# A change to a kernel

A Trainium2 kernel in raw Bass. Each change is traced through the code before it is run; then its result is given, and at the end why.

## The inputs

From the reference program:

~~~python
D_MODEL = 1024
BATCH = 1
SEQ = 256
DEPTH = 2
CHUNK = 64
N_A_LAYERS = DEPTH // 2
N_B_LAYERS = DEPTH - N_A_LAYERS
EPS = 1e-6
MA_HEADS = 8
MA_QK = 64
MA_V = D_MODEL // MA_HEADS
MA_CONV = 4
MA_QK_COLS = 2 * MA_HEADS * MA_QK
MA_PROJ = MA_QK_COLS + 2 * D_MODEL + 2 * MA_HEADS
SB_HEADS = 16
SB_DIM = D_MODEL // SB_HEADS
SB_BLOCK = 128
PEER_HEADS = 8
PEER_NKEYS = 128
PEER_EXPERTS = PEER_NKEYS * PEER_NKEYS
PEER_QDIM = 256
PEER_TOPK = 16
PEER_BLOCK = 128
PLE_DIM = 256
N_MIXERS = 2
D_FF = 2816
FFN_HALF = 0.5
MLA_HEADS = 16
MLA_Q_RANK = 512
MLA_KV_RANK = 256
MLA_NOPE = 64
MLA_ROPE = 32
MLA_V = 64
ROPE_THETA = 10000.0
FOX_HEADS = 16
FOX_HEAD_DIM = 64
Q_BLOCK = 128
N_MLA_LAYERS = (DEPTH + N_MIXERS - 1) // N_MIXERS
N_FOX_LAYERS = DEPTH // N_MIXERS
_drawn_inputs = setup_inputs
def setup_inputs(seed=0):
    out = dict(first_inputs(seed))
    for name, value in second_inputs(seed + 1).items():
        if name != "x":
            out[name + "_2"] = value
    return out
def setup_inputs(seed=0):
    import zlib
    import numpy as np
    out = dict(_drawn_inputs(seed))
    spreads = {}
    factors = {'ada_b': 3.315,
     'norm_mix_g': 6.409,
     'norm_ffn_g': 4.495,
     'ma_hnorm_g': 7.991,
     'kv_ada_b': 8.0,
     'kv_norm_g': 8.0,
     'k_norm_g': 8.0,
     'sb_q_norm_g': 8.0,
     'mla_g_q_lat_2': 3.612,
     'mla_g_qn_2': 3.76,
     'mla_g_kn_2': 3.477,
     'fox_g_qn_2': 3.949,
     'fox_g_kn_2': 3.056,
     'g_ple_2': 5.648}
    for name, (base, spread) in spreads.items():
        noise = np.random.default_rng([zlib.crc32(name.encode()), seed]).standard_normal(out[name].shape)
        drawn = base * np.exp(spread * noise) if base else spread * noise
        out[name] = __import__('jax').numpy.asarray(drawn.astype(out[name].dtype))
    for name, factor in factors.items():
        out[name] = (out[name] * factor).astype(out[name].dtype)
    return out
~~~

## The kernel

This version passes the check below. Parts that the changes do not touch are left out, as marked.

~~~python
import math
from contextlib import ExitStack
import numpy as np
import concourse.bass as bass
from concourse import mybir
F32 = mybir.dt.float32
F32R = mybir.dt.float32r
I32 = mybir.dt.int32
U32 = mybir.dt.uint32
ALU = mybir.AluOpType
ACT = mybir.ActivationFunctionType
AX = mybir.AxisListType
P = 128
S = 256
NT = S // P
D = 1024
KD = D // P
TW = 512
EPS = 1e-6
HUGE = 3.0e38
MH, MQK, MV = 8, 64, 128
SH, SD = 16, 64
PH, PK, PTOP = 8, 128, 16
PSLOTS = PH * PTOP
FF = 2816
FB = FF // P
AH = 16
MLA_Q, MLA_KV, NOPE, ROPE, AV = 512, 256, 64, 32, 64
MLA_D = NOPE + ROPE
FOX_D = 64
HG = 4
RING = 6
# ... lines 33 to 38 stand in the diff
def build(nc, d):
    ctx = ExitStack()
    with ctx:
        def sb(name, shape, dt=F32):
            return ctx.enter_context(nc.sbuf_tensor("sb_" + name, shape, dt))
        def sem(name):
            return ctx.enter_context(nc.semaphore(name))
        X = sb("x", [P, NT, D])
        H = sb("h", [P, NT, D])
        xt_at = nc.sbuf_base
        XT = (sb("xT_hi", [P, KD, S], F32R), sb("xT_lo", [P, KD, S], F32R))
        XTF = nc.alloc_sbuf_tensor_at("sb_xT_whole", [P, 2 * KD * S], F32, offset=xt_at)
        MOD = sb("mod", [P, 6 * D])
        GAIN = sb("gain", [P, 2, D])
# ... lines 53 to 57 left out
        WHF = nc.alloc_sbuf_tensor_at("sb_w_hi_whole", [P, RING * UNIT], F32, offset=wh_at)
# ... lines 59 to 63 left out
        ident = sb("ident", [P, P])
        ones = sb("ones", [P, P])
        after = sb("after", [P, P])
        before = sb("before", [P, P])
        upto = sb("upto", [P, P])
        causal = sb("causal", [P, S])
        zrow = sb("zrow", [P, TW])
        iota16 = sb("iota16", [P, 16])
        eps = sb("eps", [P, 1])
# ... lines 73 to 76 left out
        unread = sb("unread", [P, 1])
        small = sb("small", [P, 256])
# ... lines 79 to 84 stand in the diff
        arena_at = nc.sbuf_base
        A = sb("arena", [P, ARENA])
        AR = nc.alloc_sbuf_tensor_at("sb_arena_r", [P, ARENA], F32R, offset=arena_at)
        PS = ctx.enter_context(nc.psum_tensor("ps", [P, 8, TW], F32))
        def part(start, *shape, of=None):
            n = int(np.prod(shape))
            assert start + n <= ARENA, (start, shape)
            v = (A if of is None else of)[:, start:start + n]
            if len(shape) == 2:
                v = v.rearrange("p (a b) -> p a b", b=shape[1])
            elif len(shape) == 3:
                v = v.rearrange("p (a b c) -> p a b c", b=shape[1], c=shape[2])
            elif len(shape) == 4:
                v = v.rearrange("p (a b c e) -> p a b c e", b=shape[1], c=shape[2], e=shape[3])
            return v
# ... lines 100 to 107 left out
        STAGES = []
        def stage(kind, **kw):
            kw["kind"] = kind
            kw["n"] = len(STAGES)
            STAGES.append(kw)
        gains = []
        def norm(src, width, gain, shift=None, scale=None, dst=None, ada=()):
            gains.append((gain, width))
            stage("norm", ada=ada, src=src, width=width, gain=len(gains) - 1, shift=shift, scale=scale,
# ... lines 117 to 127 stand in the diff
            return MOD[:, i * D:(i + 1) * D]
        def copy_to(dst, width=TW):
            return lambda t, j: ("copy", dst[:, t, j * width:(j + 1) * width])
# ... lines 131 to 139 stand in the diff
        m_v = part(4096, NT, MH, MV + 1)
# ... lines 141 to 149 stand in the diff
        headnorm(MH, MV, (m_h, "ma_hnorm_g", 1.0), times=m_o, ada=(26, 27))
# ... lines 151 to 153 left out
        stage("linearT", weights="peer_w_q0", tiles=4, dst=(part(0, 16, S, of=AR), part(4096, 16, S, of=AR)))
# ... lines 155 to 159 left out
        stage("weave", loads=loads * NT, gain=len(gains))
# ... lines 161 to 185 stand in the diff
        turn([(lambda t, h: a_q[:, t, h * MLA_D:(h + 1) * MLA_D], AH, MLA_D, a_qT),
# ... lines 187 to 190 left out
        linear("mla_w_o", KD, 2, TW, residual(None))
# ... lines 192 to 201 stand in the diff
              (lambda t, h: f_z[:, t, D + h * FOX_D:D + (h + 1) * FOX_D], AH, FOX_D, f_kT)], decay=True)
# ... lines 203 to 208 left out
        stage_done = sem("stage_done")
# ... lines 210 to 216 left out
        w_loaded = [sem(f"w_loaded{q}") for q in range(RING)]
        unit_used = sem("unit_used")
        hi_ready = sem("hi_ready")
        lo_ready = sem("lo_ready")
        names = ["bank_ready", "bank_free0", "bank_free1", "rms_ready", "h_ready", "sq_ready", "sum_ready", "scaled_ready",
                 "turned", "turned_taken0", "turned_taken1",
                 "gates_in", "log_in", "log_out", "scan_ready", "rowsT_ready", "rows_taken", "floor_ready",
# ... lines 224 to 230 stand in the diff
                 "parts_ready", "whole_ready", "whole_taken", "claimed", "mixed",
# ... lines 232 to 235 left out
        SEM = {n: sem(n) for n in names}
        row_loaded = [sem(f"row_loaded{q}") for q in range(ROWS)]
# ... lines 238 to 245 left out
        def own_counts(st):
            k = st["kind"]
            c = {}
# ... lines 249 to 255 stand in the diff
            elif k == "gates":
# ... lines 257 to 280 left out
            elif k == "softmax":
                n = AH // HG
# ... lines 283 to 289 stand in the diff
        base = []
        running = {n: 0 for n in names}
        running.update(sines_ready=1)
        units_before = 0
        norms_before = 0
        split_before = 0
        for st in STAGES:
# ... lines 297 to 300 left out
            st["units"] = {"linear": st.get("tiles", 0) * st.get("kc", 0) // 2,
                           "linearT": st.get("tiles", 0) * KD // 2, "gates": st.get("groups", 0), "subkeys": 1,
                           "ffn": 3 * FB}.get(st["kind"], 0)
# ... lines 304 to 308 left out
        for st, after_ in zip(STAGES, STAGES[1:] + [{}]):
# ... lines 310 to 315 stand in the diff
            return w // 4, w // 2 % 2, w % 2
# ... lines 317 to 333 left out
            last(1)
# ... lines 335 to 344 stand in the diff
            def more(*shape):
# ... lines 346 to 387 left out
        w_query = WHF[:, 1024:2048].rearrange("p (a b) -> p a b", b=TW)
# ... lines 389 to 394 stand in the diff
# ... lines 395 to 408 left out
        fx = small[0:16, :]
# ... lines 410 to 420 left out
        f_gate = part(0, 2, S)
        f_raw = part(2 * S, 2, S)
# ... lines 423 to 428 left out
# ... lines 429 to 434 stand in the diff
            if isinstance(q, int) and q < st.get("split_before", 0):
                return
            upper_part(act, st, q, turn)
        def upper_part(act, st, q, turn=0):
            pos, n = st["unit0"] + q, st["floats"]
            act.wait_ge(w_loaded[pos % RING], (turn + pos // RING + 1) * 16)
            nc.scalar.activation(WH[:, pos % RING, 0:n], W[:, pos % RING, 0:n], ACT.Copy).then_inc(hi_ready, 1)
        def split_lo(dve, st, q, turn=0):
# ... lines 443 to 445 left out
        def lower_part(eng, e, st, q, turn=0):
            pos, n = st["unit0"] + q, st["floats"]
            eng.wait_ge(hi_ready, st["split0"] + q + 1 + turn * RING)
            e.tensor_tensor(WL[:, pos % RING, 0:n], W[:, pos % RING, 0:n],
                            WH[:, pos % RING, 0:n].bitcast(F32), ALU.subtract).then_inc(lo_ready, 1)
        block = ctx.enter_context(nc.Block())
        @block.sync
        def _(sp):
# ... lines 454 to 459 left out
            for st in STAGES:
# ... lines 461 to 468 left out
                for n, (name, idx, floats) in enumerate(st.get("loads", ())):
                    sp.wait_ge(unit_used, pos + n + 1)
                    sp.dma_start(W[:, (pos + n) % RING, 0:floats], d[name][idx]
                                 ).then_inc(w_loaded[(pos + n) % RING], 16)
                for n, c in enumerate(st.get("ada", ())):
                    for u in range(KD // 2):
                        pos = st["ada0"] + 4 * n + u
                        sp.wait_ge(unit_used, pos + 1)
# ... lines 477 to 483 stand in the diff
        def _(pool):
# ... lines 485 to 537 left out
            for st in STAGES:
# ... lines 539 to 545 left out
# ... lines 546 to 552 stand in the diff
# ... lines 553 to 561 left out
        def _(pe):
# ... lines 563 to 573 left out
            def moving(st, q, turn, lhs, kc, width, halves, free):
                per = kc // 2
# ... lines 576 to 596 stand in the diff
                if n >= len(pairs):
                    pe.wait_ge(SEM["parts_ready"], at(st, "parts_ready", n - len(pairs) + 1))
# ... lines 599 to 629 left out
                for j in range(st["tiles"]):
# ... lines 631 to 687 left out
            def norm(st):
                dst = st["dst"]
                if st["ada"]:
                    modulations(st)
                else:
                    keep_warm(12)
                transposes(st, [(lambda t, c: dst(t)[:, c * P:(c + 1) * P], st["width"] // P, P, XT)])
                if not st["ada"]:
                    keep_warm(4)
# ... lines 697 to 726 left out
            def subkeys(st):
                keep_warm(8)
                w = [x[:, 0:2 * PK].rearrange("p (k n) -> p k n", n=PK) for x in unit_of(st, 0)]
                for t in range(NT):
                    for b in range(16):
# ... lines 732 to 734 left out
                        if b % 4 == 3:
                            ins.then_inc(unit_used if t * 4 + b // 4 == 7 else SEM["bank_ready"], 1)
# ... lines 737 to 742 stand in the diff
                            tr(PS[:, 2, 0:P], EXPERTF[:, t, :], ident[:, :]).then_inc(SEM["list_turned"], 1)
                        return
                    if k == 0:
                        pe.wait_ge(SEM["weights_ready"], w // 2 + 1)
                        tr(PS[:, 2, P:2 * P], WEIGHTS[:, t, :], ident[:, :]).then_inc(SEM["weights_turned"], 1)
# ... lines 748 to 881 left out
            def softmax(st):
# ... lines 883 to 897 left out
                for g in range(AH // HG):
# ... lines 899 to 912 left out
                    for h in range(HG):
# ... lines 914 to 917 left out
                        mm(o(1), probT[:, late:late + P], v(0, hh), start=True, stop=False)
# ... lines 919 to 930 stand in the diff
                        ins.then_inc(unit_used, 1)
                def down(q, f, turn, lap):
                    pe.wait_ge(SEM["hidden_ready"], at(st, "hidden_ready", f + 1) + lap)
                    w = unit_of(st, q, turn)
                    for t in range(NT):
                        for n, (x, c) in enumerate(PASSES):
                            for half in range(2):
                                ins = mm(PS[:, 4 + 2 * t + half, :], f_hidden[x][:, f % 2, t * P:(t + 1) * P],
                                         w[c][:, half * TW:(half + 1) * TW], start=False, stop=False,
# ... lines 940 to 945 stand in the diff
# ... lines 946 to 948 left out
                down(3 * FB - 1, FB - 1, 0, 0)
# ... lines 950 to 963 stand in the diff
            def load_gain(n):
                name, width = gains[n]
                act.dma_start(GAIN[:, n % 2, 0:width], d[name].partition_broadcast(P)).then_inc(gain_loaded[n % 2], 16)
# ... lines 967 to 970 left out
            act.dma_start(bias16[:, :], d["fox_b_f"]).then_inc(inputs_loaded, 16)
# ... lines 972 to 976 left out
# ... lines 977 to 982 stand in the diff
                    act.dma_start(st["fetch"][1], d[st["fetch"][0]]).then_inc(fetched, 16)
                for q in range(per):
                    split_hi(act, st, q)
# ... lines 986 to 991 stand in the diff
                            if t == 0:
# ... lines 993 to 1003 stand in the diff
                    split_hi(act, st, q)
                for j in range(st["tiles"]):
# ... lines 1006 to 1021 left out
            def gates(st):
# ... lines 1023 to 1026 left out
                if st["groups"] == 2:
# ... lines 1028 to 1032 left out
                    act.wait_ge(SEM["rowsT_ready"], at(st, "rowsT_ready", 1))
# ... lines 1034 to 1040 stand in the diff
                n = 0
# ... lines 1042 to 1060 left out
            def norm(st):
                if st["gain"] + 1 < len(gains):
                    load_gain(st["gain"] + 1)
                if st["n"] == 1:
                    act.wait_ge(inputs_loaded, 16 * 5)
                w = st["width"]
                for t in range(NT):
                    f(st["dst"](t), st["src"](t), ACT.Square, accum_out=ss[:, t:t + 1])
                    act.drain()
                    f(rms[:, t:t + 1], ss[:, t:t + 1], ACT.Sqrt, scale=1.0 / w, bias=eps[:, 0:1]
                      ).then_inc(SEM["rms_ready"], 1)
                modulations(st)
                split_ahead(st)
                taken(st, [(None, w // P, P, XT)])
# ... lines 1075 to 1146 left out
            def weave(st):
                def pick_exp(b, n):
                    act.wait_ge(SEM["top_shifted"], at(st, "top_shifted", n + 1))
# ... lines 1150 to 1155 stand in the diff
                    if w == 1 and k == 2:
                        pick_exp(PICK_SECOND, 0)
                def chain(t):
                    turns, cols, units = 16 * t, 12 * t, st["unit0"] + len(st["loads"]) // NT * t
# ... lines 1160 to 1269 left out
            def softmax(st):
                probs, probT = soft_bufs(st)
                load_table(ACT.Exp)
                for g in range(AH // HG):
# ... lines 1274 to 1282 left out
                    for n in (0, 2):
                        act.wait_ge(SEM["probsT_ready"], at(st, "probsT_ready", 3 * g + n + 1))
                        f(probT[:, n * TW:(n + 1) * TW], PS[:, 3 + n, :], ACT.Copy).then_inc(SEM["probsT_taken0"], 1)
# ... lines 1286 to 1300 stand in the diff
                enter(act, st)
# ... lines 1302 to 1306 left out
                if st["kind"] in ("weave", "ffn", "softmax", "mlstm") or \
# ... lines 1308 to 1319 stand in the diff
                    split_lo(dve, st, q)
# ... lines 1321 to 1326 stand in the diff
                            if t == 0:
# ... lines 1328 to 1345 stand in the diff
                    split_lo(dve, st, q)
                for j in range(st["tiles"]):
# ... lines 1348 to 1369 left out
            def gates(st):
                for g in range(st["groups"]):
                    split_lo(dve, st, g)
                if st["groups"] == 2:
# ... lines 1374 to 1380 left out
                    dve.drain().then_inc(SEM["scan_ready"], 1)
# ... lines 1382 to 1387 stand in the diff
# ... lines 1388 to 1406 left out
            def norm(st):
                w, n = st["width"], st["gain"]
                gain_wait(st)
                g = GAIN[:, n % 2, 0:w]
                if st["scale"] is not None:
                    tt(g, g, st["scale"], ALU.mult)
                for t in range(NT):
                    dve.wait_ge(SEM["rms_ready"], at(st, "rms_ready", t + 1))
                    v.reciprocal(rs[:, t:t + 1], rms[:, t:t + 1])
                    dve.drain()
                    ins = stt(st["dst"](t), st["src"](t), rs[:, t:t + 1], g, ALU.mult, ALU.mult)
                    if st["shift"] is not None:
                        dve.drain()
                        ins = tt(st["dst"](t), st["dst"](t), st["shift"], ALU.add)
                    ins.then_inc(SEM["h_ready"], 1)
                if st["shift"] is not None:
                    dve.drain()
                taken(st, [(None, w // P, P, XT)])
# ... lines 1425 to 1644 left out
                    def norm(n, shift, scale):
                        g = gain_of(n, D)
                        tt(g, g, scale, ALU.mult)
                        if n != 1:
                            dve.wait_ge(SEM["norm_root"], 2 * t + (n > 0) + 1)
                            v.reciprocal(rs[:, ROOT:ROOT + 1], rms[:, ROOT:ROOT + 1])
                        dve.drain()
                        stt(h, x, rs[:, ROOT:ROOT + 1], g, ALU.mult, ALU.mult).then_inc(SEM["gain_used"], 1)
                        dve.drain()
                        tt(h, h, shift, ALU.add).then_inc(SEM["normed"], 1)
# ... lines 1655 to 1821 left out
# ... lines 1822 to 1839 stand in the diff
            for st in STAGES:
# ... lines 1841 to 1847 stand in the diff
    a = {k: np.asarray(v) for k, v in inputs.items()}
    def tiles(w, width):
# ... lines 1850 to 1888 left out
    t["ma_w_vo"] = tiles(w[:, D:3 * D], TW)
# ... lines 1890 to 1901 left out
    t["mla_w_in"] = tiles(a["mla_w_in_2"][0], 400)
    t["mla_g_q_lat"] = a["mla_g_q_lat_2"][0]
    t["mla_w_uq"] = tiles(a["mla_w_uq_2"][0], TW)
    t["mla_g_kv_lat"] = a["mla_g_kv_lat_2"][0]
    t["mla_w_ukv"] = tiles(a["mla_w_ukv_2"][0], TW)
# ... lines 1907 to 1910 left out
    t["fox_w_in"] = tiles(w[:, :3 * D], TW)
# ... lines 1912 to 1929 left out
~~~

## The check

Each version is built for the chip and then run in the instruction-level simulator with its race detector on. The run must end, and the outputs must be finite and agree with the reference within bounds. A version can fail by a data race, a semaphore race, a deadlock, NaN or inf, wrong values, a read of memory that it has not written, or a refusal by the build. The simulator fills memory that was never written with NaN and refuses most reads of bytes that still belong to an earlier tile. The race detector takes semaphore waits and drains, with what follows from them, as order. Queue order serves between TensorE's matmuls and transposes, except in the row-tile case below; on another engine it does not order a compute instruction's write after an earlier compute instruction's read, whatever the distance. It also counts as data races, when nothing orders them, two engines on one PSUM bank and 32-partition quadrant, reads included; two matmuls from different row tiles of one tiling mode into one bank and quadrant; and two Pool instructions in which different Q7 cores both read or both write the same 16 partitions, the cores being counted from each operand's start partition. A wait on an engine's compute instruction covers its earlier compute instructions. Most reads of SBUF or PSUM bytes last written under another tensor's name are refused, padding included.

## Change 1, to the kernel above

~~~diff
--- before.py
+++ after.py
@@ -33,6 +33,7 @@
 UNIT = 2 * TW
 PAIRS = 3
 AHEAD = 1
+EARLY = 3
 ROWS = 12
 TICK = 4
 TICKS = PSLOTS // TICK
@@ -79,6 +80,11 @@
         bias8 = sb("bias8", [16, 2])
         bias16 = sb("bias16", [16, 1])
         posi = sb("posi", [P, NT], I32)
+        rs_row = sb("rs_row", [P, S])
+        gain_cols = sb("gain_cols", [P, 70])
+        tok_sum = sb("tok_sum", [P, 6])
+        tok_rms = sb("tok_rms", [P, 6])
+        tok_rs = sb("tok_rs", [P, 6])
         rope_int = sb("rope_int", [P, NT * ROPE // 2], I32)
         r_freq_own = sb("rope_freq", [P, ROPE // 2])
         ARENA = 18432
@@ -117,11 +123,20 @@
                   dst=dst or (lambda t: H[:, t, 0:width]))
         def turn(jobs, decay=False, fetched=0):
             stage("turn", jobs=jobs, decay=decay, fetched=fetched)
-        def linear(name, kc, tiles, width, out, fetch=None):
-            stage("linear", weights=name, kc=kc, tiles=tiles, width=width, out=out, fetch=fetch)
+        def linear(name, kc, tiles, width, out, fetch=None, root=None, xt=0, soft=False):
+            stage("linear", weights=name, kc=kc, tiles=tiles, width=width, out=out, fetch=fetch, root=root, xt=xt,
+                  soft=soft)
         def headnorm(heads, hd, *sides, times=None, ada=()):
             stage("headnorm", heads=heads, hd=hd, sides=sides, gain=len(gains), times=times, ada=ada)
             gains.extend((gain, heads * hd if times is not None else hd) for _, gain, _ in sides)
+        column_gains = []
+        def prep(*parts_, soft=True, row=False, pairs=None):
+            parts_ = [dict(src=src, chunks=chunks, gain=sum(n for _, n in column_gains[:k]), xt=xt, root=root)
+                      for src, chunks, gain, xt, root in parts_
+                      for k in [len(column_gains)] for _ in [column_gains.append((gain, chunks))]]
+            stage("prep", parts=parts_, soft=soft, row=row)
+        def model_prep(gain, soft=True, row=False):
+            prep((lambda t: X[:, t, :], KD, gain, 0, 0), soft=soft, row=row)
         def model_norm(gain, shift=None, scale=None, ada=()):
             norm(lambda t: X[:, t, :], D, gain, shift, scale, ada=ada)
         def mod(i):
@@ -131,9 +146,9 @@
         def residual(gate):
             return lambda t, j: ("residual", X[:, t, j * TW:(j + 1) * TW],
                                  None if gate is None else gate[:, j * TW:(j + 1) * TW])
-        def ffn(name, gain):
-            model_norm(gain)
-            stage("ffn", weights=name)
+        def ffn(name, gain, soft=True):
+            model_prep(gain, soft=soft, row=True)
+            stage("ffn", weights=name, soft=True)
         stage("ada", ada=range(0, 4))
         model_norm("norm_mix_g0", mod(0), mod(1), ada=(4, 5))
         m_qk, m_conv = part(0, 8, S), part(2048, 8, S)
@@ -141,9 +156,8 @@
         m_o = part(6160, NT, D)
         m_h = part(8208, NT, D)
         stage("linearT", weights="ma_w_qk", tiles=2, dst=m_qk)
-        stage("linear", weights="ma_w_vo", kc=KD, tiles=4, width=TW,
-              out=lambda t, j: ("copy by ACT", m_v[:, t, 4 * j:4 * j + 4, 0:MV]) if j < 2
-              else ("sigmoid", m_o[:, t, (j - 2) * TW:(j - 1) * TW]))
+        linear("ma_w_vo", KD, 4, TW, lambda t, j: ("copy by ACT", m_v[:, t, 4 * j:4 * j + 4, 0:MV]) if j < 2
+               else ("sigmoid", m_o[:, t, (j - 2) * TW:(j - 1) * TW]))
         stage("gates", weights="ma_w_g", groups=2, m=MH, ada=(6, 7, 8))
         stage("conv", ada=(9, 10, 11))
         stage("mlstm", ada=(12, 13, 14, 15, 24, 25))
@@ -161,25 +175,25 @@
         for _ in range(NT):
             gains.extend([("kv_norm_g", D), ("norm_mix_g1", D), ("k_norm_g", SD), ("sb_q_norm_g", SD), ("norm_ffn_g1", D)])
         def embed(i):
-            model_norm(f"g_ple{i}")
+            model_prep(f"g_ple{i}")
             e_g, e_p = part(0, NT, D), part(2048, NT, 256)
             linear(f"ple_gate{i}", KD, 2, TW, lambda t, j: ("sigmoid", e_g[:, t, j * TW:(j + 1) * TW]),
-                   fetch=(f"p{i}", e_p))
+                   fetch=(f"p{i}", e_p), root=0, soft=True)
             turn([(lambda t, k: e_p[:, t, k * P:(k + 1) * P], 2, P, XT)], fetched=i + 1)
             linear(f"ple_proj{i}", 2, 2, TW,
                    lambda t, j: ("residual", X[:, t, j * TW:(j + 1) * TW], e_g[:, t, j * TW:(j + 1) * TW]))
-        ffn("ffn1_0", "g_ffn1_0")
-        model_norm("g_mix_0")
+        ffn("ffn1_0", "g_ffn1_0", soft=False)
+        model_prep("g_mix_0")
         a_z = part(0, NT, 800)
         a_kv = MOD[:, 0:NT * 2 * D].rearrange("p (t n) -> p t n", t=NT)
         a_q = part(1600, NT, AH * MLA_D)
         a_k = part(4672, NT, AH * MLA_D)
         a_qT, a_kT = part(7744, AH, S), part(11840, AH, S)
-        linear("mla_w_in", KD, 2, 400, copy_to(a_z, 400))
-        norm(lambda t: a_z[:, t, 0:MLA_Q], MLA_Q, "mla_g_q_lat")
-        linear("mla_w_uq", MLA_Q // P, 3, TW, copy_to(a_q))
-        norm(lambda t: a_z[:, t, MLA_Q:MLA_Q + MLA_KV], MLA_KV, "mla_g_kv_lat")
-        linear("mla_w_ukv", MLA_KV // P, 4, TW, copy_to(a_kv))
+        linear("mla_w_in", KD, 2, 400, copy_to(a_z, 400), root=0, soft=True)
+        prep((lambda t: a_z[:, t, 0:MLA_Q], MLA_Q // P, "mla_g_q_lat", 0, 1),
+             (lambda t: a_z[:, t, MLA_Q:MLA_Q + MLA_KV], MLA_KV // P, "mla_g_kv_lat", MLA_Q // P, 2), soft=False)
+        linear("mla_w_uq", MLA_Q // P, 3, TW, copy_to(a_q), root=1, soft=True)
+        linear("mla_w_ukv", MLA_KV // P, 4, TW, copy_to(a_kv), root=2, xt=MLA_Q // P)
         stage("mla_keys", z=a_z, kv=a_kv, k=a_k)
         headnorm(AH, MLA_D, (a_q, "mla_g_qn", MLA_D ** -0.5), (a_k, "mla_g_kn", 1.0))
         stage("rope", parts=(a_q, a_k))
@@ -192,10 +206,10 @@
         ffn("ffn2_0", "g_ffn2_0")
         embed(0)
         ffn("ffn1_1", "g_ffn1_1")
-        model_norm("g_mix_1")
+        model_prep("g_mix_1", row=True)
         f_z = part(0, NT, 3 * D)
         f_qT, f_kT = part(6144, AH, S), part(10240, AH, S)
-        linear("fox_w_in", KD, 6, TW, copy_to(f_z))
+        linear("fox_w_in", KD, 6, TW, copy_to(f_z), root=0, soft=True)
         stage("gates", weights="fox_w_g", groups=1, m=AH)
         headnorm(AH, FOX_D, (f_z[:, :, 0:D], "fox_g_qn", FOX_D ** -0.5), (f_z[:, :, D:2 * D], "fox_g_kn", 1.0))
         turn([(lambda t, h: f_z[:, t, h * FOX_D:(h + 1) * FOX_D], AH, FOX_D, f_qT),
@@ -224,7 +238,9 @@
                  "decay_spread", "exponent_ready", "exp_ready", "scores_ready", "scores_taken", "probs_ready", "pv_ready",
                  "pv_taken", "max_ready", "probsT_ready",
                  "probsT_taken0", "probsT_taken1", "conv_ready",
-                 "hidden_silu", "hidden_raw", "hidden_hi", "hidden_ready",
+                 "hidden_gate", "hidden_silu", "hidden_raw",
+                 "x_added", "chunk_turned", "chunk_hi", "chunk_lo", "root_ready", "rs_ready", "diag_ready", "rs_spread",
+                 "row_ready", "gains_turned", "gates_scaled", "hidden_hi", "hidden_ready",
                  "angles_ready", "sines_ready", "top_shifted", "top_exp", "picked",
                  "expert_free", "mix_free", "dots_ready", "gelu_ready", "weights_ready", "list_turned", "listed",
                  "weights_turned", "wide_ready",
@@ -249,7 +265,16 @@
             if k == "ada":
                 return c
             elif k == "linear":
-                c = dict(bank_ready=st["tiles"], bank_free0=st["tiles"], bank_free1=st["tiles"])
+                c = dict(bank_ready=st["tiles"])
+                if st["out"](0, 0)[0] == "residual":
+                    c.update(x_added=2 * st["tiles"])
+                else:
+                    c.update(bank_free0=st["tiles"], bank_free1=st["tiles"])
+            elif k == "prep":
+                n = sum(p["chunks"] for p in st["parts"])
+                c = dict(chunk_turned=n, chunk_hi=n, chunk_lo=n, root_ready=len(st["parts"]), rs_ready=len(st["parts"]))
+                if st["row"]:
+                    c.update(diag_ready=1, rs_spread=1, row_ready=1)
             elif k == "linearT":
                 n = (4 if isinstance(st["dst"], tuple) else 2) * st["tiles"]
                 c = dict(bank_ready=3 * st["tiles"], turned_taken0=n, turned_taken1=n)
@@ -283,7 +308,7 @@
                 c = dict(scores_ready=n, scores_taken=n, max_ready=n, exp_ready=n, probsT_ready=3 * n, probsT_taken0=2 * n,
                          probsT_taken1=n, pv_ready=n, pv_taken=n)
             elif k == "ffn":
-                c = dict(hidden_silu=FB, hidden_raw=FB, hidden_hi=FB, hidden_ready=FB, mixed=1)
+                c = dict(x_added=2 * NT, hidden_gate=FB, hidden_silu=FB, hidden_raw=FB, hidden_hi=FB, hidden_ready=FB, mixed=1)
             elif k == "rope":
                 c = dict(angles_ready=1, sines_ready=1)
             return c
@@ -310,6 +335,22 @@
             st["next"] = after_ if st["kind"] in ("norm", "turn") and after_.get("units") else None
             if st["next"]:
                 after_["split_before"] = min(AHEAD, after_["units"])
+        for n, st in enumerate(STAGES):
+            st["row_of"] = STAGES[n - 1] if n and STAGES[n - 1].get("row") else None
+            after_ffn = n and STAGES[n - 1]["kind"] == "ffn"
+            if st["kind"] == "prep":
+                st["bank0"] = 0 if after_ffn else 4
+                if n and STAGES[n - 1]["kind"] in ("linear", "ffn"):
+                    STAGES[n - 1]["ahead"] = STAGES[n + 1]
+                else:
+                    st["ahead"] = STAGES[n + 1]
+                STAGES[n + 1]["split_before"] = min(EARLY, STAGES[n + 1]["units"])
+                STAGES[n + 1]["chunks"] = st
+            st["pairs"] = [(4, 5), (6, 7), (2, 3)] if n and STAGES[n - 1]["kind"] == "prep" and not STAGES[n - 1]["bank0"] \
+                else [(0, 1), (2, 3), (4, 5)]
+        groups = [0]
+        for st in STAGES[1:]:
+            groups.append(groups[-1] + (not st.get("soft")))
         def at(st, name, n=0):
             return base[st["n"]][name] + n
         def window(w):
@@ -335,10 +376,11 @@
         def spare_banks(st):
             return [(6, 7)] if st["kind"] == "mlstm" else [(4, 5), (6, 7)]
         def enter(eng, st):
-            if st["n"]:
-                eng.wait_ge(stage_done, 4 * st["n"])
-        def leave(eng):
-            eng.drain().then_inc(stage_done, 1)
+            if st["n"] and not st.get("soft"):
+                eng.wait_ge(stage_done, 4 * groups[st["n"]])
+        def leave(eng, st):
+            if st["n"] + 1 == len(STAGES) or not STAGES[st["n"] + 1].get("soft"):
+                eng.drain().then_inc(stage_done, 1)
         QUERY = (part(0, 16, S, of=AR), part(4096, 16, S, of=AR))
         def picking(t, score, cand, hot, rest, h0=0, heads=PH):
             at_ = [0]
@@ -389,6 +431,7 @@
         w_queryT = WHF[:, 2048:4096].rearrange("p (a b) -> p a b", b=P)
         w_score = WHF[:, 0:2048].rearrange("p (a b) -> p a b", b=PK)
         ROOT = 40
+        w_gains = WHF[:, 4096:4224]
         def by_block(x, t):
             return x[:, 0:(t + 1) * TW].rearrange("p (h b s) -> p b h s", b=t + 1, s=P)
         R0 = 10256
@@ -429,6 +472,8 @@
         r_int = rope_int[:, :]
         r_tmp = part(16128, 4 * AH * (ROPE // 2))
         rope_loaded = sem("rope_loaded")
+        gains_loaded = sem("gains_loaded")
+        f_diag = part(17408, NT, P)
         def used(pos, turn=0):
             return RING + pos + 1 + turn * RING
         def split_hi(act, st, q, turn=0):
@@ -477,7 +522,7 @@
                         sp.dma_start(W[:, pos % RING, :],
                                      d["ada_w0"][4 * c + u] if c < 12 else d["ada_w1"][4 * (c - 12) + u]
                                      ).then_inc(w_loaded[pos % RING], 16)
-            sp.wait_ge(stage_done, 4 * len(STAGES))
+            sp.wait_ge(stage_done, 4 * (groups[-1] + 1))
             sp.dma_start(d["out"], X[:, :, :]).then_inc(stored, 16)
             sp.wait_ge(stored, 16)
         @block.gpsimd
@@ -546,7 +591,7 @@
                 elif st.get("next"):
                     for q in range(st["next"]["split_before"]):
                         lower_part(pool, nc.gpsimd, st["next"], q)
-                leave(pool)
+                leave(pool, st)
         def ffn_schedule(eng, unit, hidden):
             for q in range(5):
                 unit(q, 0)
@@ -576,21 +621,45 @@
                 for u in range(per):
                     w = [x[:, 0:2 * width].rearrange("p (k n) -> p k n", n=width)
                          for x in unit_of(st, q * per + u, turn)]
+                    if q == 0:
+                        chunks_ready(st, 2 * u + 2)
                     for t in range(halves):
                         if u == 0 and free is not None:
                             pe.wait_ge(SEM[f"bank_free{t}"], at(st, f"bank_free{t}", q - PAIRS + 1) + free)
                         for k in range(2):
                             for n, (a, b) in enumerate(PASSES):
-                                ins = mm(PS[:, 2 * (q % PAIRS) + t, 0:width], lhs(a, 2 * u + k, t), w[b][:, k, :],
+                                ins = mm(PS[:, st["pairs"][q % PAIRS][t], 0:width], lhs(a, 2 * u + k, t), w[b][:, k, :],
                                          start=u + k + n == 0, stop=u == per - 1 and k == 1 and n == 2)
                         if t == halves - 1:
                             ins.then_inc(unit_used, 1)
                         elif u == per - 1:
                             ins.then_inc(SEM["bank_ready"], 1)
+            def chunks_ready(st, n):
+                if st.get("chunks"):
+                    pe.wait_ge(SEM["chunk_lo"], at(st["chunks"], "chunk_lo", n))
+            def spread_roots(st, bank):
+                if st["row_of"]:
+                    pe.wait_ge(SEM["diag_ready"], at(st["row_of"], "diag_ready", 1))
+                    for t in range(NT):
+                        ins = mm(PS[:, bank, t * P:(t + 1) * P], ones[:, :], f_diag[:, t, :], start=True, stop=True)
+                    ins.then_inc(SEM["rs_spread"], 1)
+            def prep(st):
+                n = 0
+                for p in st["parts"]:
+                    for c in range(p["chunks"]):
+                        if st["soft"]:
+                            pe.wait_ge(SEM["x_added"], at(st, "x_added") - (2 if c < KD // 2 else 0))
+                        for t in range(NT):
+                            ins = tr(PS[:, st["bank0"] + n // 2, n % 2 * S + t * P:n % 2 * S + (t + 1) * P],
+                                     p["src"](t)[:, c * P:(c + 1) * P], ident[:, :])
+                        ins.then_inc(SEM["chunk_turned"], 1)
+                        n += 1
             def linear(st):
                 for j in range(st["tiles"]):
-                    moving(st, j, 0, lambda a, k, t: XT[a][:, k, t * P:(t + 1) * P], st["kc"], st["width"], NT,
+                    moving(st, j, 0, lambda a, k, t: XT[a][:, st["xt"] + k, t * P:(t + 1) * P], st["kc"], st["width"], NT,
                            0 if j >= PAIRS else None)
+                    if j == 0:
+                        spread_roots(st, 0)
             def products(st, n):
                 pairs = spare_banks(st)
                 bank, c = pairs[n % len(pairs)][0], st["ada"][n]
@@ -737,6 +806,9 @@
             def weave(st):
                 def gather(w, k):
                     layer, t, kind = window(w)
+                    if w == 0 and k == 4:
+                        pe.wait_ge(gains_loaded, 16 * len(column_gains))
+                        tr(PS[:, 3, 0:70], w_gains[0:70, :], ident[0:70, 0:70]).then_inc(SEM["gains_turned"], 1)
                     if kind == 0:
                         if k == 20:
                             pe.wait_ge(SEM["picked"], at(st, "picked", (0, 1, 3, 5)[w // 2]))
@@ -919,12 +991,12 @@
                         ins = mm(o(1), probT[:, late + P:late + S], v(1, hh), start=False, stop=True)
                     ins.then_inc(SEM["pv_ready"], 1)
             def ffn(st):
-                for b in range(4):
-                    mm(PS[:, 4 + b, :], zrow[:, 0:P], zrow[:, :], start=True, stop=False, skip_group_check=True)
                 def gate_up(q, f, turn, lap):
                     for a in range(2):
                         w = [x.rearrange("p (k n) -> p k n", n=P) for x in unit_of(st, q + a, turn)]
                         for k in range(KD):
+                            if a == 0 and isinstance(q, int) and q == 0:
+                                chunks_ready(st, k + 1)
                             for n, (x, c) in enumerate(PASSES):
                                 ins = mm(PS[:, f % 2, a * S:(a + 1) * S], w[c][:, k, :], XT[x][:, k, :],
                                          start=k + n == 0, stop=k == KD - 1 and n == 2)
@@ -940,6 +1012,9 @@
                                          skip_group_check=True)
                     ins.then_inc(unit_used, 1)
                 gate_up(0, 0, 0, 0)
+                spread_roots(st, 2)
+                for b in range(4):
+                    mm(PS[:, 4 + b, :], zrow[:, 0:P], zrow[:, :], start=True, stop=False, skip_group_check=True)
                 with pe.Fori(0, (FB - 2) // 2) as i:
                     for b in range(2):
                         gate_up(2 + 3 * b, b + 1, i, i * 2)
@@ -950,14 +1025,14 @@
                 for b in range(4):
                     ins = mm(PS[:, 4 + b, :], zrow[:, 0:P], zrow[:, :], start=False, stop=True, skip_group_check=True)
                 ins.then_inc(SEM["mixed"], 1)
-            parts = dict(ada=ada, topk=modulations, conv=modulations, norm=norm, headnorm=headnorm, linear=linear,
+            parts = dict(prep=prep, ada=ada, topk=modulations, conv=modulations, norm=norm, headnorm=headnorm, linear=linear,
                          linearT=linearT, gates=gates, mlstm=mlstm, turn=turn, subkeys=subkeys, weave=weave,
                          softmax=softmax, ffn=ffn)
             for st in STAGES:
                 enter(pe, st)
                 if st["kind"] in parts:
                     parts[st["kind"]](st)
-                leave(pe)
+                leave(pe, st)
         @block.scalar
         def _(act):
             f = nc.scalar.activation
@@ -977,6 +1052,30 @@
             f(ccol[:, :], ccol[:, :], ACT.Silu).then_inc(SEM["sines_ready"], 1)
             def load_table(func):
                 f(unread[:, :], eps[:, :], func)
+            def ahead(st):
+                if st.get("ahead"):
+                    for q in range(st["ahead"]["split_before"]):
+                        upper_part(act, st["ahead"], q)
+            def prep(st):
+                n = 0
+                for p in st["parts"]:
+                    for c in range(p["chunks"]):
+                        act.wait_ge(SEM["chunk_turned"], at(st, "chunk_turned", n + 1))
+                        f(XT[0][:, p["xt"] + c, :], PS[:, st["bank0"] + n // 2, n % 2 * S:(n % 2 + 1) * S], ACT.Copy,
+                          scale=gain_cols[:, p["gain"] + c:p["gain"] + c + 1]).then_inc(SEM["chunk_hi"], 1)
+                        n += 1
+                ahead(st)
+                for p in st["parts"]:
+                    w, r = p["chunks"] * P, slice(2 * p["root"], 2 * p["root"] + 2)
+                    for t in range(NT):
+                        f(H[:, t, 0:w], p["src"](t), ACT.Square, accum_out=tok_sum[:, r.start + t:r.start + t + 1])
+                    act.drain()
+                    f(tok_rms[:, r], tok_sum[:, r], ACT.Sqrt, scale=1.0 / w, bias=eps[:, 0:1]
+                      ).then_inc(SEM["root_ready"], 1)
+            def roots_spread(st, bank):
+                if st["row_of"]:
+                    act.wait_ge(SEM["rs_spread"], at(st["row_of"], "rs_spread", 1))
+                    f(rs_row[:, :], PS[:, bank, 0:S], ACT.Copy).then_inc(SEM["row_ready"], 1)
             def linear(st):
                 per = st["kc"] // 2
                 if st.get("fetch"):
@@ -986,6 +1085,12 @@
                 for j in range(st["tiles"]):
                     for q in range((j + 1) * per, min((j + 2) * per, st["units"])):
                         split_hi(act, st, q)
+                    if j == st["tiles"] - 1:
+                        ahead(st)
+                    if j == 0:
+                        roots_spread(st, 0)
+                        if st["root"] is not None:
+                            act.wait_ge(SEM["rs_ready"], at(st, "rs_ready"))
                     for t in range(NT):
                         what, dst, *_ = st["out"](t, j)
                         if what in ("sigmoid", "copy by ACT") or (what == "copy" and t == 0):
@@ -993,11 +1098,15 @@
                                 act.wait_ge(SEM["bank_ready"], at(st, "bank_ready", j + 1))
                             else:
                                 act.wait_ge(unit_used, used(st["unit0"] + (j + 1) * per - 1))
-                            src = PS[:, 2 * (j % PAIRS) + t, 0:st["width"]]
+                            src = PS[:, st["pairs"][j % PAIRS][t], 0:st["width"]]
                             if len(dst.shape) == 3:
                                 src = src.rearrange("p (a b) -> p a b", b=dst.shape[2])
-                            f(dst, src, ACT.Sigmoid if what == "sigmoid" else ACT.Copy
-                              ).then_inc(SEM[f"bank_free{t}"], 1)
+                            func = ACT.Sigmoid if what == "sigmoid" else ACT.Copy
+                            if st["root"] is None:
+                                ins = f(dst, src, func)
+                            else:
+                                ins = f(dst, src, func, scale=tok_rs[:, 2 * st["root"] + t:2 * st["root"] + t + 1])
+                            ins.then_inc(SEM[f"bank_free{t}"], 1)
             def linearT(st):
                 parts_ = isinstance(st["dst"], tuple)
                 for q in range(4):
@@ -1034,7 +1143,8 @@
                     f(m_floor, PS[:, 3, 0:NT * MH].rearrange("p (a b) -> p a b", b=MH), ACT.Exp
                       ).then_inc(SEM["floor_ready"], 1)
                 else:
-                    f(fx, PS[0:AH, 0, 0:S], ACT.Identity, bias=bias16[:, 0:1])
+                    act.wait_ge(SEM["gates_scaled"], 1)
+                    f(fx, fx, ACT.Identity, bias=bias16[:, 0:1])
                     act.drain().then_inc(SEM["gates_in"], 1)
                     log_sigmoid_in(AH, fx, f_l, f_e)
             def taken(st, jobs):
@@ -1150,6 +1260,15 @@
                     f(b["best"], b["best"], ACT.Exp).then_inc(SEM["top_exp"], 1)
                 def gather(w, k):
                     layer, t, kind = window(w)
+                    if w == 0 and k == 0:
+                        row = 0
+                        for name, n in column_gains:
+                            act.dma_start(w_gains[row:row + n, :], d[name].rearrange("(k p) -> k p", p=P)
+                                          ).then_inc(gains_loaded, 16)
+                            row += n
+                    if w == 0 and k == 4:
+                        act.wait_ge(SEM["gains_turned"], 1)
+                        f(gain_cols[:, :], PS[:, 3, 0:70], ACT.Copy)
                     if kind and k == 0:
                         act.wait_ge(SEM["dots_ready"], w // 2 + 1)
                         f(GELU[:, t, :], DOTS[:, t, :], ACT.Gelu).then_inc(SEM["gelu_ready"], 1)
@@ -1286,15 +1405,18 @@
             def ffn(st):
                 def hidden(fb, i):
                     b = fb % 2
-                    act.wait_ge(unit_used, used(st["unit0"] + (1 if fb == 0 else 3 * fb), i))
-                    f(f_gate[:, b, :], PS[:, b, 0:S], ACT.Silu).then_inc(SEM["hidden_silu"], 1)
+                    if isinstance(i, int) and fb == 0:
+                        roots_spread(st, 2)
+                    act.wait_ge(SEM["hidden_gate"], at(st, "hidden_gate", fb + 1) + 2 * i)
+                    f(f_gate[:, b, :], f_gate[:, b, :], ACT.Silu).then_inc(SEM["hidden_silu"], 1)
                     act.wait_ge(SEM["hidden_raw"], at(st, "hidden_raw", fb + 1) + 2 * i)
                     f(f_hidden[0][:, b, :], f_raw[:, b, :], ACT.Copy).then_inc(SEM["hidden_hi"], 1)
                 ffn_schedule(act, lambda q, i: split_hi(act, st, q, i), hidden)
+                ahead(st)
             def rope(st):
                 act.wait_ge(SEM["angles_ready"], at(st, "angles_ready", 1))
                 f(r_cs, r_ang, ACT.Sin).then_inc(SEM["sines_ready"], 1)
-            parts = dict(ada=modulations, norm=norm, linear=linear, linearT=linearT, gates=gates, conv=conv, mlstm=mlstm,
+            parts = dict(prep=prep, ada=modulations, norm=norm, linear=linear, linearT=linearT, gates=gates, conv=conv, mlstm=mlstm,
                          headnorm=headnorm, turn=turn, subkeys=subkeys, topk=topk,
                          weave=weave, softmax=softmax, ffn=ffn, rope=rope)
             for st in STAGES:
@@ -1308,12 +1430,35 @@
                         st["kind"] == "linear" and st["weights"].startswith("ple_gate"):
                     act.drain()
                     load_table(ACT.Sqrt)
-                leave(act)
+                leave(act, st)
         @block.vector
         def _(dve):
             v = nc.vector
             tt, ts, stt, cp = v.tensor_tensor, v.tensor_scalar, v.scalar_tensor_tensor, v.tensor_copy
             dve.wait_ge(consts_ready, 1)
+            def ahead(st):
+                if st.get("ahead"):
+                    for q in range(st["ahead"]["split_before"]):
+                        lower_part(dve, nc.vector, st["ahead"], q)
+            def prep(st):
+                n = 0
+                for p in st["parts"]:
+                    for c in range(p["chunks"]):
+                        dve.wait_ge(SEM["chunk_hi"], at(st, "chunk_hi", n + 1))
+                        stt(XT[1][:, p["xt"] + c, :], PS[:, st["bank0"] + n // 2, n % 2 * S:(n % 2 + 1) * S],
+                            gain_cols[:, p["gain"] + c:p["gain"] + c + 1], XT[0][:, p["xt"] + c, :].bitcast(F32),
+                            ALU.mult, ALU.subtract).then_inc(SEM["chunk_lo"], 1)
+                        n += 1
+                ahead(st)
+                for m, p in enumerate(st["parts"]):
+                    r = slice(2 * p["root"], 2 * p["root"] + 2)
+                    dve.wait_ge(SEM["root_ready"], at(st, "root_ready", m + 1))
+                    v.reciprocal(tok_rs[:, r], tok_rms[:, r]).then_inc(SEM["rs_ready"], 1)
+                if st["row"]:
+                    dve.drain()
+                    for t in range(NT):
+                        ins = ts(f_diag[:, t, :], ident[:, :], tok_rs[:, t:t + 1], None, ALU.mult)
+                    ins.then_inc(SEM["diag_ready"], 1)
             def linear(st):
                 per = st["kc"] // 2
                 for q in range(per):
@@ -1321,6 +1466,8 @@
                 for j in range(st["tiles"]):
                     for q in range((j + 1) * per, min((j + 2) * per, st["units"])):
                         split_lo(dve, st, q)
+                    if j == st["tiles"] - 1:
+                        ahead(st)
                     for t in range(NT):
                         what, dst, *gate = st["out"](t, j)
                         if what == "residual" or (what == "copy" and t == 1):
@@ -1328,18 +1475,22 @@
                                 dve.wait_ge(SEM["bank_ready"], at(st, "bank_ready", j + 1))
                             else:
                                 dve.wait_ge(unit_used, used(st["unit0"] + (j + 1) * per - 1))
-                            src = PS[:, 2 * (j % PAIRS) + t, 0:st["width"]]
+                            src = PS[:, st["pairs"][j % PAIRS][t], 0:st["width"]]
                             if what == "copy":
                                 if len(dst.shape) == 3:
                                     src = src.rearrange("p (a b) -> p a b", b=dst.shape[2])
-                                cp(dst, src).then_inc(SEM[f"bank_free{t}"], 1)
+                                if st["root"] is None:
+                                    ins = cp(dst, src)
+                                else:
+                                    ins = ts(dst, src, tok_rs[:, 2 * st["root"] + t:2 * st["root"] + t + 1], None, ALU.mult)
+                                ins.then_inc(SEM[f"bank_free{t}"], 1)
                             elif gate[0] is None:
-                                tt(dst, dst, src, ALU.add).then_inc(SEM[f"bank_free{t}"], 1)
+                                tt(dst, dst, src, ALU.add).then_inc(SEM["x_added"], 1)
                             else:
                                 tmp = H[:, t, j * TW:(j + 1) * TW]
-                                tt(tmp, gate[0], src, ALU.mult).then_inc(SEM[f"bank_free{t}"], 1)
+                                tt(tmp, gate[0], src, ALU.mult)
                                 dve.drain()
-                                tt(dst, dst, tmp, ALU.add)
+                                tt(dst, dst, tmp, ALU.add).then_inc(SEM["x_added"], 1)
             def linearT(st):
                 parts_ = isinstance(st["dst"], tuple)
                 for q in range(4):
@@ -1382,6 +1533,8 @@
                     dve.wait_ge(SEM["rowsT_ready"], at(st, "rowsT_ready", 1))
                     cp(m_rT, PS[:, 2, 0:NT * MH].rearrange("p (a b) -> p a b", b=MH)).then_inc(SEM["rows_taken"], 1)
                 else:
+                    dve.wait_ge(unit_used, used(st["unit0"]))
+                    tt(fx, PS[0:AH, 0, 0:S], rs_row[0:AH, :], ALU.mult).then_inc(SEM["gates_scaled"], 1)
                     log_sigmoid_cumsum(st, AH, fx, f_e, f_l, f_c)
                     ts(f_c[0:AH, :], f_c[0:AH, :], -1.0, None, ALU.mult)
             def taken(st, jobs):
@@ -1822,18 +1975,25 @@
             def ffn(st):
                 def hidden(fb, i):
                     b = fb % 2
+                    if isinstance(i, int) and fb == 0:
+                        dve.wait_ge(SEM["row_ready"], at(st["row_of"], "row_ready", 1))
+                    dve.wait_ge(unit_used, used(st["unit0"] + (1 if fb == 0 else 3 * fb), i))
+                    tt(f_gate[:, b, :], PS[:, b, 0:S], rs_row[:, :], ALU.mult).then_inc(SEM["hidden_gate"], 1)
+                    tt(f_raw[:, b, :], PS[:, b, S:2 * S], rs_row[:, :], ALU.mult)
+                    dve.drain()
                     dve.wait_ge(SEM["hidden_silu"], at(st, "hidden_silu", fb + 1) + 2 * i)
-                    tt(f_raw[:, b, :], f_gate[:, b, :], PS[:, b, S:2 * S], ALU.mult
-                       ).then_inc(SEM["hidden_raw"], 1)
+                    tt(f_raw[:, b, :], f_raw[:, b, :], f_gate[:, b, :], ALU.mult).then_inc(SEM["hidden_raw"], 1)
                     dve.wait_ge(SEM["hidden_hi"], at(st, "hidden_hi", fb + 1) + 2 * i)
                     tt(f_hidden[1][:, b, :], f_raw[:, b, :], f_hidden[0][:, b, :].bitcast(F32), ALU.subtract
                        ).then_inc(SEM["hidden_ready"], 1)
                 ffn_schedule(dve, lambda q, i: split_lo(dve, st, q, i), hidden)
+                ahead(st)
                 dve.wait_ge(SEM["mixed"], at(st, "mixed", 1))
-                for t in range(NT):
-                    stt(X[:, t, :], PS[:, 4 + 2 * t:6 + 2 * t, :].rearrange("p a b -> p (a b)"), 0.5, X[:, t, :],
-                        ALU.mult, ALU.add)
-            parts = dict(norm=norm, linear=linear, linearT=linearT, gates=gates, conv=conv, mlstm=mlstm,
+                for c in range(2):
+                    for t in range(NT):
+                        x = X[:, t, c * TW:(c + 1) * TW]
+                        stt(x, PS[:, 4 + 2 * t + c, :], 0.5, x, ALU.mult, ALU.add).then_inc(SEM["x_added"], 1)
+            parts = dict(prep=prep, norm=norm, linear=linear, linearT=linearT, gates=gates, conv=conv, mlstm=mlstm,
                          headnorm=headnorm, turn=lambda st: taken(st, st["jobs"]), subkeys=subkeys, topk=topk,
                          weave=weave, softmax=softmax, mla_keys=mla_keys, rope=rope,
                          ffn=ffn)
@@ -1841,7 +2001,7 @@
                 enter(dve, st)
                 if st["kind"] in parts:
                     parts[st["kind"]](st)
-                leave(dve)
+                leave(dve, st)
 def kernel(**inputs):
     from concourse import bacc
     from concourse.bass_utils import run_bass_kernel_spmd
~~~

### Trace

1. Hunks in order.
- Constants: `EARLY = 3`.
- New SBUF: `rs_row` [P,256], `gain_cols` [P,70], `tok_sum/tok_rms/tok_rs` [P,6], about 1.4 KiB per partition.
- Stage list: a `prep` kind replaces most `norm` stages; `linear` gains `root`, `xt`, `soft`; `ffn` becomes a soft stage after a row prep.
- Semaphores: `hidden_gate`, `x_added`, `chunk_turned/hi/lo`, `root_ready`, `rs_ready`, `diag_ready`, `rs_spread`, `row_ready`, `gains_turned`, `gates_scaled`. Counts are in `own_counts`; residual linears drop `bank_free`.
- Planning: `bank0` is 0 after an ffn, else 4; `ahead`, `chunks`, `pairs`, `groups`. `enter` and `leave` skip the barrier for soft stages.
- Views: `w_gains` over WHF, `f_diag` at arena 17408.
- TensorE: `chunks_ready`, `spread_roots`, `prep`; the gain transpose into bank 3; the ffn zeroing of banks 4 to 7 moves after `gate_up(0)`.
- ScalarE: `ahead`, `prep`, `roots_spread`, scaled copies, gain loads, Silu from SBUF.
- VectorE: `ahead`, `prep`, scaled copies, gates scaling, hidden products, split residual adds.

2. Count of gain columns. Preps: ffn1_0 8, g_mix_0 8, q_lat 4, kv_lat 2, ffn2_0 8, g_ple0 8, ffn1_1 8, g_mix_1 8, and a second ffn2 8 and ple 8 by the layer pattern. The sum is 70, which matches `gain_cols` and `w_gains[0:70, :]`. Whether WHF 4096:4224 is idle in the weave is in omitted lines.

3. Barrier counts. `groups[n]` rises only at non-soft stages, and `leave` increments only when the next stage is not soft. Non-soft entry number g therefore waits `4*g` with four engines having left g times. The last stage always leaves, so sync's `4 * (groups[-1] + 1)` is met.

4. Does a soft prep read X too early? A two-tile residual linear gives `x_added` 4; `at(st, "x_added") - 2` means both t of tile 0, columns 0 to 511, exactly chunks 0 to 3. The ffn tail increments in c-outer, t-inner order, so the first two are again columns 0 to 511. Chunks 4 to 7 wait for all four. X is complete for each read.

5. Do soft stages collide in banks? After an ffn, prep uses banks 0 to 3 while the VectorE tail reads 4 to 7; hidden reads of banks 0 and 1 precede the tail on VectorE, and a wait on `x_added` covers them. The next linear's first pair is (4,5); its matmuls follow on TensorE the chunk 4 transposes, which waited for the whole tail. After a residual linear on (0,1),(2,3), prep uses 4 to 7. The stage-to-stage handover is separate.

6. Inside one prep, first trip: ffn1_0, `bank0` = 4. TensorE writes `PS[:, st["bank0"] + n // 2, n % 2 * S + t * P:...]`.
- n=0: bank 4, columns 0 to 255, then `chunk_turned` +1.
- n=1: bank 4 again (1 // 2 = 0), columns 256 to 511.
- n=2: bank 5, columns 0 to 255.
- n=7: bank 7, columns 256 to 511.
ScalarE waits `chunk_turned` at n+1. With chunk 0 counted, it reads bank 4, columns 0 to 255, on all 128 partitions.

7. What keeps TensorE's n=1 writes after that read? TensorE's loop holds one wait, on `x_added`, and only `if st["soft"]`. ffn1_0's prep is `soft=False`, so its transposes of chunk 1 run with no wait at all. In a soft prep the wait concerns X, and nothing waits `chunk_hi` or `chunk_lo` before the next transpose. So ScalarE's read of bank 4 for chunk 0 is unordered with TensorE's write of bank 4 for chunk 1. The columns are disjoint, but the Trainium skill's PSUM page says that access by two engines to one bank and 32-partition quadrant collides whatever the addresses. All four quadrants are shared here.

8. A second pairing in the same loop: VectorE waits `chunk_hi` at n+1 and reads chunk n. At n=0 ScalarE has finished chunk 0 and goes on to chunk 1 in bank 4 after `chunk_turned` 2. VectorE's `stt` over bank 4, columns 0 to 255, and ScalarE's Copy over bank 4, columns 256 to 511, have no order: ScalarE never waits `chunk_lo`. Two readers count too. The middle trip n=4 (VectorE) against n=5 (ScalarE) meets in bank 6, and the last, n=6 against n=7, in bank 7.

9. Could a whole-bank order come from elsewhere? `chunks_ready` waits `chunk_lo`, but in the following linear or ffn on TensorE, after all transposes of the prep are issued. `ahead` comes after ScalarE's chunk loop. Nothing closes the pairs of steps 7 and 8.

10. Is the ffn's own use of these banks safe? `gate_up(0, ...)` goes through `chunks_ready(st, k + 1)` up to 8 before `spread_roots(st, 2)` and the zeroing of banks 4 to 7, so every chunk is read by then. Bank 2 goes TensorE, `rs_spread`, ScalarE, `row_ready`, VectorE.

11. Hidden pipeline. VectorE reads bank b twice, then increments `hidden_raw` after `hidden_silu`; ScalarE now reads only SBUF. `gate_up(2)` follows `down(0)` on TensorE, which waited `hidden_ready`, so bank 0 is rewritten after VectorE's reads. f_gate and f_raw at block 2 are rewritten after `unit_used` for unit 6, past the down unit 4.

12. Read of `tok_rs` on VectorE in mla_w_uq tile 0, t=1. `kc` = 4 gives per = 2; 3 units were split ahead during mla_w_in, so `unit_used` for unit 1 does not depend on any VectorE instruction after the reciprocal. No drain precedes `ts(dst, src, tok_rs...)`; only another reciprocal and the split of unit 3 stand between. The Trainium skill's VectorE page measures that such a same-engine read can be stale, and that one intervening op removed it; whether the detector flags it at this distance is uncertain. In mla_w_in, unit 3 is split after the reciprocal, so its `lo_ready` leads through TensorE back to VectorE and orders the read there.

13. Deadlock check on `ahead`: the three early units need ring slots freed by units six earlier. For mla_w_in they are units 8 to 10, needing units 2 to 4 used; with two tiles, no `bank_free` wait stands in TensorE's way.

14. Weighing. The bank sharing of steps 7 and 8 is in every prep, unordered on all schedules, and first met in ffn1_0's prep; the missing drain of step 12 comes later and is less certain. Nothing printed suggests a build refusal or a hang. The forecast is a data race on PSUM bank 4 between TensorE's transposes and ScalarE's copy, with ScalarE against VectorE beside it.

Verdict before the run: it fails with a data race (chance of passing: 6 in 100).

### Result

The version failed with a data race.

~~~text
PsumBankConflict: PSUM bank conflict (core 0): Activation READ(ps) and the earlier PE WRITE(ps) both use PSUM bank 4, partitions 0-31, and nothing orders them: the earlier instruction is PE instruction #2925 and engine Activation is only synchronized with PE instructions through #2923.
Prior Instruction I-10348 :  PE Matmult out=[dt.float32@ps_set+2432:[[4096, 128], [1, 128]]] in=[dt.float32@sb_ident_set:[[128, 128], [1, 128]], dt.float32@sb_x_set+1152:[[2048, 128], [1, 128]]] start_tensor_calc=True stop_tensor_calc=True is_transpose=True tile_size=(128, 128) tile_position=(0, 0)  update:S[chunk_turned]++1
Current Instruction I-14275 : ACT Activation wait:S[chunk_turned]>=1 out=[dt.float32r@sb_xT_hi_set:[[2048, 128], [1, 256]]] in=[dt.float32@ps_set+2048:[[4096, 128], [1, 256]], 0, dt.float32@sb_gain_cols_set:[[70, 128], [1, 1]], 0] func=ActivationFunctionType.Copy  update:S[chunk_hi]++1
~~~

## Trying a fix

Step 7: PE's `ps` offset 2432 is bank 4, chunk 1, t=1; ACT's 2048 is chunk 0, released by `chunk_turned` 1. Waiting per bank instead of per chunk orders this and step 8's ACT/DVE pair; an unconditional drain also closes step 12's `tok_rs` read.

~~~diff
--- before.py
+++ after.py
@@ -1061,5 +1061,5 @@
                 for p in st["parts"]:
                     for c in range(p["chunks"]):
-                        act.wait_ge(SEM["chunk_turned"], at(st, "chunk_turned", n + 1))
+                        act.wait_ge(SEM["chunk_turned"], at(st, "chunk_turned", n - n % 2 + 2))
                         f(XT[0][:, p["xt"] + c, :], PS[:, st["bank0"] + n // 2, n % 2 * S:(n % 2 + 1) * S], ACT.Copy,
                           scale=gain_cols[:, p["gain"] + c:p["gain"] + c + 1]).then_inc(SEM["chunk_hi"], 1)
@@ -1445,5 +1445,5 @@
                 for p in st["parts"]:
                     for c in range(p["chunks"]):
-                        dve.wait_ge(SEM["chunk_hi"], at(st, "chunk_hi", n + 1))
+                        dve.wait_ge(SEM["chunk_hi"], at(st, "chunk_hi", n - n % 2 + 2))
                         stt(XT[1][:, p["xt"] + c, :], PS[:, st["bank0"] + n // 2, n % 2 * S:(n % 2 + 1) * S],
                             gain_cols[:, p["gain"] + c:p["gain"] + c + 1], XT[0][:, p["xt"] + c, :].bitcast(F32),
@@ -1455,6 +1455,6 @@
                     dve.wait_ge(SEM["root_ready"], at(st, "root_ready", m + 1))
                     v.reciprocal(tok_rs[:, r], tok_rms[:, r]).then_inc(SEM["rs_ready"], 1)
+                dve.drain()
                 if st["row"]:
-                    dve.drain()
                     for t in range(NT):
                         ins = ts(f_diag[:, t, :], ident[:, :], tok_rs[:, t:t + 1], None, ALU.mult)
~~~

Each bank now passes whole from TensorE to ScalarE to VectorE. Every prep has 8 or 6 chunks, an even count, so the last pair's wait is met; soft preps change their `x_added` wait only at chunk 4, a pair boundary. No later chunk waits on an earlier reader, so no cycle arises. Bank handovers between soft stages recount clean. A race hidden in left-out lines or a wrong value remains the risk. Chance of passing: 77 in 100.

The patched version passed the check.

The run confirms the per-bank waits: a pass, though the patched version was not run on a chip. They cure the fault. They give up the overlap of two engines on the two chunks of one bank; TensorE still runs on into later banks. The moved `dve.drain()` was not tried alone, so its need is not proven. No other printed place shows the same slip.

## Why change 1 failed

The deciding rule comes from the check's statement and the Trainium skill's PSUM page alike: two engines on one bank and 32-partition quadrant need an order, whatever the columns. Before the change these chunks went through `transposes` and `taken`, likely ordered by `turned` and `turned_taken0`; their bodies are left out.

A chip is exposed too: that page measures `PSUM_COLLISION` and wrong read data for such an overlap.

The trace in hindsight. The forecast of the trace was right, and step 7 decided it.

Step 8's ScalarE-against-VectorE reads follow from the same layout, but the failing run stopped before reporting any. The patched version orders both.

Step 12's doubt, VectorE reading `tok_rs` in `mla_w_uq` without a drain, was never put to the check: the patched version drains after the reciprocals of every prep. Whether the detector would have flagged the read stays open.

Step 2 left the use of WHF in the weave to omitted lines; the patched version's pass shows no fault there.

To carry over. When a change passes chunks through PSUM between two or more engines, list which chunks share a bank and a 32-partition quadrant. Check that each write or read there is ordered against the other engines' use of every such chunk, even if the columns are disjoint.
